# A change to a kernel

A Trainium2 kernel in raw Bass. Each change is traced through the code before it is run; then its result is given, and at the end why.

## The inputs

From the reference program:

~~~python
D_MODEL = 1024
BATCH = 1
SEQ = 512
DEPTH = 1
GRID_W = 64
CTX_LEN = 256
DN_HEADS = 4
DN_DK = 128
DN_DV = 128
DN_QK = DN_HEADS * DN_DK
DN_WIDTH = DN_HEADS * DN_DV
DN_CONV_DIM = 2 * DN_QK + DN_WIDTH
SHORT_CONV = 7
CHUNK = 64
CF_CH = 512
CF_K = 31
D_MIX = DN_WIDTH + CF_CH
OFF_Z = DN_CONV_DIM
OFF_BA = OFF_Z + DN_WIDTH
OFF_CF = OFF_BA + 4 * DN_HEADS
D_IN = OFF_CF + 2 * CF_CH
N_EXPERTS = 64
TOP_K = 6
N_GROUPS = 8
TOPK_GROUPS = 4
D_EXPERT = 256
D_SHARED = 256
ROUTED_SCALE = 2.5
MOE_BLOCK = 128
EPS = 1e-6
DEPTH_2 = 2
N_MIXERS = 2
N_RWKV = (DEPTH_2 + N_MIXERS - 1) // N_MIXERS
N_MLA = DEPTH_2 // N_MIXERS
NORM_EPS = 1e-6
RWKV_HEAD = 64
RWKV_HEADS = D_MODEL // RWKV_HEAD
DECAY_LORA = 64
ICLR_LORA = 64
GN_EPS = 64e-5
N_DIR = 2
MLA_HEADS = 16
QK_NOPE = 64
QK_ROPE = 32
V_HEAD = 64
Q_LORA = 384
KV_LORA = 256
MLA_GATE = MLA_HEADS * V_HEAD
MLA_IN = Q_LORA + KV_LORA + QK_ROPE + MLA_GATE
ROPE_THETA = 10000.0
Q_BLOCK = 128
_drawn_inputs = setup_inputs
def setup_inputs(seed=0):
    out = dict(first_inputs(seed))
    for name, value in second_inputs(seed + 1).items():
        if name != "x":
            out[name + "_2"] = value
    return out
def setup_inputs(seed=0):
    import zlib
    import numpy as np
    out = dict(_drawn_inputs(seed))
    spreads = {}
    factors = {'ctx': 3.147,
     'c_ctx': 4.871,
     'g_mix': 3.051,
     'dn_norm_g': 3.258,
     'cf_ln_g': 3.809,
     'cf_ln_b': 4.56,
     'g_final': 2.72,
     'norm_g_2': 3.564,
     'rwkv_w1_2': 8.0,
     'rwkv_w2_2': 8.0,
     'rwkv_a0_2': 8.0,
     'rwkv_k_k_2': 3.235,
     'rwkv_k_a_2': 3.672,
     'rwkv_lnx_g_2': 7.849,
     'rwkv_lnx_b_2': 8.0,
     'mla_q_norm_g_2': 8.0,
     'mla_w_qb_2': 3.534,
     'mla_kv_norm_g_2': 8.0}
    for name, (base, spread) in spreads.items():
        noise = np.random.default_rng([zlib.crc32(name.encode()), seed]).standard_normal(out[name].shape)
        drawn = base * np.exp(spread * noise) if base else spread * noise
        out[name] = jnp.asarray(drawn.astype(out[name].dtype))
    for name, factor in factors.items():
        out[name] = (out[name] * factor).astype(out[name].dtype)
    return out
~~~

## The kernel

This version passes the check below. Parts that the changes do not touch are left out, as marked.

~~~python
from contextlib import ExitStack, contextmanager
import concourse.bass as bass
from concourse import mybir
F32 = mybir.dt.float32
ALU = mybir.AluOpType
ACT = mybir.ActivationFunctionType
AX = mybir.AxisListType
P = 128
D = 1024
KD = D // P
TC, TX = 256, 512
NT = (TC + TX) // P
JC = TC // P
JX = TX // P
TT = TC + TX
# ... lines 16 to 32 left out
def sbuf(nc, name, shape, dtype):
    USED[name] = USED.get(name, 0) + 1
    return nc.sbuf_tensor(f"{name}_{USED[name]}", shape, dtype)
def held(nc, stack, names):
    return {n: stack.enter_context(nc.semaphore("held_" + n)) for n in names.split()}
@contextmanager
def phase(nc, names, before=None, later=None):
    with ExitStack() as own:
        by_name = {n: own.enter_context(nc.semaphore(n)) for n in names.split()}
# ... lines 42 to 68 left out
MASK_NAMES = ["ident", "ones", "strF", "incF", "strB", "incB", "cumF", "cumB"]
# ... lines 70 to 73 left out
TOKEN_COL = SLOT_COL + NE
SUM_COL = TOKEN_COL + 6 * JX
CONST_COLS = SUM_COL + 2
RC = 32
FA_, FR_, FB_, FK_ = range(4)
SCAN_TILES = (tuple(range(NT)), tuple(range(JC))[::-1] + tuple(range(JC, NT))[::-1])
PAIR_COL = CONST_COLS
# ... lines 81 to 85 left out
def constants():
    import numpy as np
    t = np.arange(P)
    s_, t_ = t[:, None], t[None, :]
    out = np.zeros((P, ALL_COLS), np.float32)
# ... lines 91 to 94 left out
    put(2, s_ < t_)
    put(3, s_ <= t_)
    put(4, s_ > t_)
    put(5, s_ >= t_)
    put(6, (s_ <= t_).astype(np.float32) - (s_ < P // 2))
    put(7, (s_ >= t_).astype(np.float32) - (s_ >= P // 2))
    out[:, MIX_COL + 0] = t < P // 2
    out[:, MIX_COL + 1] = t >= P // 2
    out[:, MIX_COL + 2] = t >= P // 2
    out[:, MIX_COL + 3] = t < P // 2
# ... lines 105 to 111 stand in the diff
        out[:, at:at + 2 * HD + RC] = 1
        out[:, at + HD:at + HD + RC] = (u < s) if d == 0 else (u > s)
        at += 2 * HD + RC
        out[:, at:at + RC + HD] = 1
        out[:, at:at + RC] = (s <= u) if d == 0 else (s >= u)
    out[:, LANE_COL:FUTURE_COL] = np.triu(np.ones((RC, RC)), 1).reshape(1, -1)
    out[:, IOTA_COL:IOTA_COL + P] = np.arange(P)
    out[:, IOTA_COL + P:ALL_COLS] = np.arange(P) * SLOTS
    e = np.arange(RC + 1)[None, :]
    for d in range(2):
# ... lines 122 to 125 left out
    out[:, EYE_COL:IOTA_COL] = t[:, None] % HD == np.arange(HD)[None, :]
# ... lines 127 to 135 left out
    pos = np.arange(TX)
    inv = 1.0 / (10000.0 ** (np.arange(0, half, 2, dtype=np.float32) / half))
    ang = np.concatenate([(pos // GRID_W)[:, None] * inv, (pos % GRID_W)[:, None] * inv], -1)
    cos, sin = np.cos(ang.astype(np.float32)).T, np.sin(ang.astype(np.float32)).T
    for at in (0, 64):
        out[at:at + 32, ROPE_COL:ROPE_COL + TX] = np.concatenate([cos, cos])
        out[at:at + 32, ROPE_COL + TX:ROPE_COL + 2 * TX] = np.concatenate([-sin, sin])
        out[at + 32:at + 64, ROPE_COL:ROPE_COL + TX] = np.concatenate([-sin, sin])
    return out
def rows_of(spec):
    at, where = 0, {}
# ... lines 147 to 158 left out
WCH = 512
RING = 3
class Stream:
    NAMES = " mw0 mw1 mw2 m_bias m_part m_evac m_added m_sum m_row "
    def __init__(self, K, S, buf, items, banks, ring=None):
        self.K, self.S, self.items, self.N = K, S, items, len(items)
        self.ring = buf("mod_ring", [P, min(RING, self.N), KD, WCH]) if ring is None else ring
        self.sums = buf("mod_sums", [P, 2, WCH])
        self.row = buf("mod_row", [2, self.N * WCH])
        self.parts, self.total = banks
        self.w_in = (S["mw0"], S["mw1"], S["mw2"])
    def load_bias(self, sp):
        for c, (_, _, b, n) in enumerate(self.items):
            src = b[n * WCH:(n + 1) * WCH].rearrange("(a n) -> a n", a=1)
            sp.dma_start(self.row[0:2, c * WCH:(c + 1) * WCH], src.broadcast_to([2, WCH])).then_inc(self.S["m_bias"], 16)
    def load(self, sp, c):
        if c >= RING:
            sp.wait_ge(self.S["m_part"], c - RING + 1)
        _, w, _, n = self.items[c]
        sp.dma_start(self.ring[:, c % RING, :, :], w.rearrange("(p k) n -> p k n", k=KD)[:, :, n * WCH:(n + 1) * WCH])\
            .then_inc(self.w_in[c % RING], 16)
    def part(self, pe, c):
        pe.wait_ge(self.w_in[c % RING], 16 * (c // RING + 1))
# ... lines 182 to 190 stand in the diff
        if c >= 2:
            act.wait_ge(self.S["m_sum"], c - 1)
        act.activation(self.sums[:, c % 2, :], self.K.bank[self.parts][:, :], ACT.Copy).then_inc(self.S["m_evac"], 1)
    def add_bias_of(self, pool, c):
        pool.wait_ge(self.S["m_evac"], c + 1)
        own = self.sums[0:2, c % 2, :]
        pool.tensor_tensor(own, own, self.row[0:2, c * WCH:(c + 1) * WCH], ALU.add).then_inc(self.S["m_added"], 1)
    def add_bias(self, pool):
        pool.wait_ge(self.S["m_bias"], 16 * self.N)
        for c in range(self.N):
            self.add_bias_of(pool, c)
    def sum(self, pe, c):
# ... lines 203 to 205 left out
        pe.matmul(self.K.bank[self.total][0:2, :], self.K.const[:, SUM_COL:SUM_COL + 2], self.sums[:, c % 2, :],
# ... lines 207 to 211 left out
def columns_mm(pe, K, bank, row, offs):
    for n, off in enumerate(offs):
        for k in range(KD):
            mm = pe.matmul(bank[:, (n * KD + k) * 2:(n * KD + k) * 2 + 2], row[0:2, off + k * P:off + (k + 1) * P],
                           K.ident[0:2, 0:2], start=True, stop=True)
# ... lines 217 to 227 left out
def opening(K, I, vecs, inv):
# ... lines 229 to 247 left out
    with ExitStack() as c, phase(nc, names) as (block, S):
        buf = lambda name, shape: c.enter_context(sbuf(nc, name, shape, F32))
# ... lines 250 to 254 left out
        def _(sp):
            vectors_in(sp, I, vec, S["vec_in"])
            M.load_bias(sp)
            for n in range(RING):
                M.load(sp, n)
            sp.dma_start(K.const[:, :], I["consts"][:, 0:CONST_COLS]).then_inc(S["consts_in"], 16)
# ... lines 261 to 264 left out
            for where, rows, dst in ((WHERE_A, rows_a, ra), (WHERE_B, rows_b, rb)):
                for name, src in rows.items():
                    sp.dma_start(dst[where[name]:where[name] + src.shape[0], :], src).then_inc(S["rows_in"], 16)
                    n += 1
            M.load(sp, RING)
# ... lines 270 to 300 left out
        def _(pe):
# ... lines 302 to 309 left out
            pe.transpose(K.bank[0][:, 0:N_A], ra[:, :], K.ident[0:N_A, 0:N_A])
            pe.transpose(K.bank[2][:, 0:N_C], rc[:, :], K.ident[0:N_C, 0:N_C])
            pe.transpose(K.bank[1][:, 0:N_B], rb[:, :], K.ident[0:N_B, 0:N_B]).then_inc(S["turned"], 1)
# ... lines 313 to 333 left out
def norm_turn(K, tiles, gain, shift, known, ahead=None, room=()):
    nc = K.nc
    N, ctx = len(tiles), [n for n, j in enumerate(tiles) if j < JC]
    names = "xn_v xn_a turned evac_v evac_a"
    with ExitStack() as c, phase(nc, names) as (block, S):
        xn = list(room)[:N]
        if len(xn) < N:
            own = c.enter_context(sbuf(nc, "norm_xn", [P, N - len(xn), D], F32))
            xn += [own[:, n, :] for n in range(N - len(xn))]
        parts = [(k, 1) for k in range(KD) if ctx] + [(k, 0) for k in range(KD)]
# ... lines 344 to 346 left out
        def source(k, is_ctx):
            if is_ctx:
                return K.bank[k // 2][:, (k % 2) * TC:(k % 2 + 1) * TC], K.hT[:, k, 0:TC]
            return K.bank[x_bank(k)][:, :], K.hT[:, k, TC:TT]
# ... lines 351 to 355 left out
        def _(act):
            for n in range(1, N, 2):
                act.activation(xn[n], K.X[:, tiles[n], :], ACT.Copy, scale=known[:, n:n + 1]).then_inc(S["xn_a"], 1)
            for k, r in parts:
# ... lines 360 to 365 left out
        def _(dve):
            for n in range(0, N, 2):
                dve.tensor_scalar(xn[n], K.X[:, tiles[n], :], known[:, n:n + 1], None, ALU.mult).then_inc(S["xn_v"], 1)
            for k, r in parts:
# ... lines 370 to 375 left out
        def _(pe):
            def ready(n):
                pe.wait_ge(S["xn_a"] if n % 2 else S["xn_v"], n // 2 + 1)
            for n in ctx:
                ready(n)
                for k in range(KD):
                    at = (k % 2) * TC + n * P
                    tr = pe.transpose(K.bank[k // 2][:, at:at + P], xn[n][:, k * P:(k + 1) * P], K.ident)
                    if n == ctx[-1]:
                        tr.then_inc(S["turned"], 1)
            for k in range(KD):
                if ctx and x_bank(k) < 4:
                    pe.wait_ge(S["evac_v"] if x_bank(k) % 2 else S["evac_a"], x_bank(k) // 2 * 2 + 2)
                for q, n in enumerate(range(len(ctx), N)):
                    if k == 0:
                        ready(n)
                    tr = pe.transpose(K.bank[x_bank(k)][:, q * P:(q + 1) * P], xn[n][:, k * P:(k + 1) * P], K.ident)
                tr.then_inc(S["turned"], 1)
UC, UX = TC + 2 * (TAPS // 2), TX + 2 * (TAPS // 2)
# ... lines 395 to 397 left out
MIXER_SEMS = " ".join(f"w_in{i}" for i in range(RING))
def load_mixer(K, I, sp, W, n):
    off, cols = MIXER_LOADS[n]
    w = I["w_in"][0].rearrange("(k p) n -> p k n", p=P)
    sp.dma_start(K.wring[:, n % RING, :, 0:cols], w[:, :, off:off + cols]).then_inc(W[f"w_in{n % RING}"], 16)
def mixer_inputs(K, I, C, zT, cfa, cfs, ba, W):
    nc = K.nc
    loads = MIXER_LOADS
    names = ("pads mm_x mm_c qkv_out conv_x conv_c silu_done plain_out ba_turned ba_out "
             + "tap_c tap_x")
    NU = 3
# ... lines 409 to 415 stand in the diff
        def _(sp):
            for n in range(RING, len(loads)):
                sp.wait_ge(S["mm_x"], 4 * (n - RING + 1))
                load_mixer(K, I, sp, W, n)
        @block.tensor
        def _(pe):
            for f in range(NQKV + n_plain):
                n, m = divmod(f, 4)
                if m == 0:
                    pe.wait_ge(w_in[n % RING], 16 * (n // RING + 1))
                if f >= 4:
                    if f - 4 < NQKV:
                        pe.wait_ge(S["qkv_out"], f - 3)
                    else:
                        pe.wait_ge(S["plain_out"], f - 3 - NQKV)
                if f < NQKV:
                    for k in range(KD):
                        mm = pe.matmul(K.bank[2 * (f % 4) + 1][:, 0:TC], K.wring[:, n % RING, k, m * P:(m + 1) * P],
                                       K.hT[:, k, 0:TC], start=(k == 0), stop=(k == KD - 1))
                    mm.then_inc(S["mm_c"], 1)
                for k in range(KD):
                    mm = pe.matmul(K.bank[2 * (f % 4)][:, :], K.wring[:, n % RING, k, m * P:(m + 1) * P],
                                   K.hT[:, k, TC:TT], start=(k == 0), stop=(k == KD - 1))
                mm.then_inc(S["mm_x"], 1)
# ... lines 440 to 453 stand in the diff
            for a, b in ((0, PAD), (PAD + TC, UC), (UC, UC + PAD), (UC + PAD + TX, UC + UX)):
                pool.memset(U[:, :, a:b], 0.0).then_inc(S["pads"], 1)
        @block.scalar
        def _(act):
            def silu(f):
                act.wait_ge(S["conv_c"], f + 1)
                act.wait_ge(S["conv_x"], f + 1)
                act.activation(C[:, f, :], C[:, f, :], ACT.Silu).then_inc(S["silu_done"], 1)
            for f in range(NQKV):
                if f >= NU:
                    act.wait_ge(S["conv_c"], f - NU + 1)
# ... lines 465 to 467 left out
                act.activation(U[:, f % NU, PAD:PAD + TC], K.bank[2 * (f % 4) + 1][:, 0:TC], ACT.Copy)
                act.activation(U[:, f % NU, UC + PAD:UC + PAD + TX], K.bank[2 * (f % 4)][:, :], ACT.Copy)\
                    .then_inc(S["qkv_out"], 1)
                if f >= 2:
                    silu(f - 2)
            for f in range(NQKV - 2, NQKV):
                silu(f)
            for m in range(n_plain):
                f = NQKV + m
                act.wait_ge(S["mm_x"], f + 1)
                which, q = divmod(m, NCF)
# ... lines 479 to 486 stand in the diff
            tap_done = (S["tap_c"], S["tap_x"])
            for f in range(NQKV):
                dve.wait_ge(S["qkv_out"], f + 1)
                for tap in range(TAPS):
                    col = WHERE_B["dn_conv_w"] + tap * NQKV + f
                    wt = K.colB[:, col:col + 1]
                    for seg, (u0, c0, n, done) in enumerate(((0, 0, TC, S["conv_c"]), (UC, TC, TX, S["conv_x"]))):
                        src, dst = U[:, f % NU, u0 + tap:u0 + tap + n], C[:, f, c0:c0 + n]
                        if tap == 0:
                            ins = dve.tensor_scalar(dst, src, wt, None, ALU.mult)
                        else:
                            dve.wait_ge(tap_done[seg], f * (TAPS - 1) + tap)
                            ins = dve.scalar_tensor_tensor(out=dst, in0=src, scalar=wt, in1=dst,
# ... lines 500 to 506 stand in the diff
    names = ("sq_done sum_done len_done inv_done turned_a turned_b out_a out_b par_in a_step d_step sums scaled "
             "sel_a sel_set wide_mm wide_out" + Stream.NAMES)
    with ExitStack() as c, phase(nc, names) as (block, S):
        buf = lambda name, shape: c.enter_context(sbuf(nc, name, shape, F32))
        M = Stream(K, S, buf, [(vecs[0], I["w_mod"][0], I["b_mod"][0], n) for n in (10, 11)], (4, 5))
        sel = buf("row_selector", [2, 2, P])
        sq, ln, nk = buf("qk_sq", [P, N, TT]), buf("qk_len", [P, N, NT]), buf("qk_inv", [P, N, NT])
        par, ea = buf("gate_par", [P, 2, 2, H1]), buf("gate_ea", [P, 2, H1])
        a, b, r, g, gl, t = (buf("gate_" + n, [P, 2, NT, H1]) for n in ("a", "b", "r", "g", "gl", "t"))
        sources = [C[:, H1 + n, :] for n in range(2 * H1)]
        into = [Ktok[:, h, :, :] for h in range(H1)] + [Vtok[:, h, :, :] for h in range(H1)]
        by_tile = lambda f: nk[:, f:f + H1, :].rearrange("p h j -> p j h")
        both = by_tile(H1).unsqueeze(1).broadcast_to([P, 2, NT, H1])
# ... lines 520 to 532 left out
        def _(pe):
            for n, src in enumerate(sources):
                for lo, hi, bank, turned, out in ((0, 4, 0, S["turned_a"], S["out_a"]), (4, NT, 1, S["turned_b"], S["out_b"])):
                    if n >= 2:
                        pe.wait_ge(out, n - 1)
                    for j in range(lo, hi):
                        tr = pe.transpose(K.bank[2 * (n % 2) + bank][:, (j - lo) * P:(j - lo + 1) * P],
                                          src[:, j * P:(j + 1) * P], K.ident)
                    tr.then_inc(turned, 1)
# ... lines 542 to 565 left out
        def _(act):
# ... lines 567 to 593 left out
            for d in range(2):
                step(act.activation(G["beta"][:, d, :, :], ba[:, :, d * 8:d * 8 + 4], ACT.Sigmoid))
# ... lines 596 to 603 left out
        def _(dve):
# ... lines 605 to 612 left out
            for d in range(2):
                dt = par[:, 1, d:d + 1, :].broadcast_to([P, NT, H1])
                ins = dve.tensor_tensor(a[:, d, :, :], ba[:, :, d * 8 + 4:d * 8 + 8], dt, ALU.add)
# ... lines 616 to 648 left out
def conformer(K, I, vecs, cfa, cfs, cfT):
# ... lines 650 to 652 left out
    with ExitStack() as c, phase(nc, names) as (block, S):
        buf = lambda name, shape: c.enter_context(sbuf(nc, name, shape, F32))
        M = Stream(K, S, buf, [(vecs[0], I["w_mod"][0], I["b_mod"][0], n) for n in range(4, 10)], (4, 5))
        sel = buf("row_selector", [2, 2, P])
        y = c.enter_context(sbuf(nc, "cf_glu", [P, NCF, TX], F32))
        z = c.enter_context(sbuf(nc, "cf_conv", [P, NCF, TX], F32))
        rms = c.enter_context(sbuf(nc, "cf_rms", [P, TX], F32))
        inv = c.enter_context(sbuf(nc, "cf_inv", [P, TX], F32))
# ... lines 661 to 755 left out
def delta_blocks(K, C, G, O, St, LT, IT, QE, lane_in, lane_out):
# ... lines 757 to 761 left out
    with ExitStack() as c, phase(nc, names) as (block, S):
        buf = lambda name, shape: c.enter_context(sbuf(nc, "db_" + name, shape, F32))
# ... lines 764 to 775 left out
        KK_, QK_, RG_, RB_ = (0, 1), (2, 3), (4, 5), (6, 7)
# ... lines 777 to 780 left out
        def _(sp):
            for n, (j, d) in enumerate(units):
                sp.wait_ge(S["lt_out"], n + 1)
                for b in range(B):
                    r = slice(b * RC, (b + 1) * RC)
# ... lines 786 to 822 left out
        def _(pe):
            def rows(j):
                for d in range(2):
# ... lines 826 to 829 left out
                    for h in range(H1):
                        tr = pe.transpose(K.bank[RG_[d]][:, h * P:(h + 1) * P], column("cumg", d, j, h), K.ident)
                    tr.then_inc(rows_mm[d], 1)
                for d in range(2):
                    if j:
                        pe.wait_ge(S["be_out"], 2 * (j - 1) + d + 1)
                    for h in range(H1):
                        tr = pe.transpose(K.bank[RB_[d]][:, h * P:(h + 1) * P], column("bn", d, j, h), K.ident)
                    tr.then_inc(rows_mm[d], 1)
# ... lines 839 to 925 left out
def delta_states(K, Ktok, Vtok, G, O, St, LT, IT, QE, lane_out):
# ... lines 927 to 931 left out
    with ExitStack() as c, phase(nc, names) as (block, S):
        buf = lambda name, shape: c.enter_context(sbuf(nc, "ds_" + name, shape, F32))
# ... lines 934 to 937 left out
        at = lambda bank, h: bank[:, h * P:(h + 1) * P]
# ... lines 939 to 947 left out
        def _(sp):
            for i in range(N):
                for d in range(2):
                    sp.wait_ge(S["z_zero"], nth(i, d))
                    for b in range(B):
                        r = slice(b * RC, (b + 1) * RC)
# ... lines 954 to 985 left out
        def _(pe):
            def turn(i, d):
# ... lines 988 to 991 left out
                for h in range(H1):
                    mm = pe.transpose(at(K.bank[A_[d]], h), Z[:, i % 2, d, h, :], K.ident)
# ... lines 994 to 1145 left out
def output_projection(K, srcT, w, gates, tiles, first_col, L, wb, delta=None, final=None):
    nc = K.nc
    with ExitStack() as c, phase(nc, "mm_done gated added sq_done v_step rms_done turned head_out g_in x_sq x_rms x_step normed stored", L) as (block, S):
        t = c.enter_context(sbuf(nc, "wo_gated", [P, 2, 512], F32))
        w_in = (S["wo_in0"], S["wo_in1"])
        units = [(n, j) for n in range(2) for j in tiles]
        N = len(tiles)
        xs = c.enter_context(sbuf(nc, "wo_stats", [P, 3, NT], F32))
# ... lines 1154 to 1158 left out
        if delta:
            O, nq, free = delta
            sq = free[:, :, :, :].rearrange("p h j n -> p (h j n)")[:, 0:JX * H1 * DK].rearrange("p (j n) -> p j n", j=JX)
            st = c.enter_context(sbuf(nc, "dr_stats", [P, 3, JX * H1], F32))
# ... lines 1163 to 1165 left out
            def _(act):
# ... lines 1167 to 1169 left out
                for i, j in enumerate(tiles):
# ... lines 1171 to 1174 left out
        if final:
            g, out = final
            gb = c.enter_context(sbuf(nc, "wo_gain", [P, D], F32))
            spare = c.enter_context(sbuf(nc, "wo_junk", [P, D], F32))
            @block.scalar
            def _(act):
                for i, j in enumerate(tiles):
# ... lines 1182 to 1186 left out
        def _(sp):
            for n in range(1 if final else 0, 2):
                load_out(w, sp, L, wb, n)
            if final:
                sp.dma_start(gb[:, :], g.partition_broadcast(P)).then_inc(S["g_in"], 16)
                for i, j in enumerate(tiles):
# ... lines 1193 to 1196 left out
        def _(pe):
            if delta:
                pe.wait_ge(S["v_step"], 6)
                for h in range(H1):
                    for j in range(JX):
                        tr = pe.transpose(K.bank[4 + h][:, j * P:(j + 1) * P], O[:, j, h * DK:(h + 1) * DK], K.ident)
                    tr.then_inc(S["turned"], 1)
# ... lines 1204 to 1213 left out
        def _(dve):
# ... lines 1215 to 1230 left out
            def norm(i):
# ... lines 1232 to 1235 left out
                x = K.X[:, tiles[i], :]
# ... lines 1237 to 1270 left out
class NextMods:
    SEMS = "vec_in vec_zero mod_silu sh_in" + Stream.NAMES
    def __init__(self, K, I, Wb, H):
        flat = Wb[:, 1:AT_ONCE, :, :].rearrange("p s w n -> p (s w n)")
        ring = flat[:, 0:RING * KD * WCH].rearrange("p (r k n) -> p r k n", r=RING, k=KD)
        at, self.H = RING * KD * WCH, H
        sums = flat[:, at:at + 2 * WCH].rearrange("p (a n) -> p a n", a=2)
        row = flat[0:2, at + 2 * WCH:at + 8 * WCH]
# ... lines 1279 to 1281 left out
        self.M = Stream(K, H, lambda name, shape: place[name],
                        [(self.silu, I["mod_w_2"][0], I["mod_b_2"][0], n) for n in range(6)], (4, 5), ring)
# ... lines 1284 to 1291 left out
def router(K, I, wt, kept, R, rw, bias, mods, Wb, shared):
    nc, M = K.nc, mods.M
    with ExitStack() as c, phase(nc, "mm_done sig_done v_step", R, mods.H) as (block, S):
        buf = lambda name, shape: c.enter_context(sbuf(nc, "rt_" + name, shape, F32))
# ... lines 1296 to 1301 left out
        def _(sp):
            for n in range(1, RING):
# ... lines 1304 to 1309 left out
        def _(pool):
            pool.memset(mods.silu, 0.0).then_inc(S["vec_zero"], 1)
            pool.wait_ge(S["m_bias"], 16 * M.N)
            for n in range(RING):
                M.add_bias_of(pool, n)
        @block.tensor
        def _(pe):
            pe.wait_ge(S["in_done"], 48)
            for j in range(JX):
                for k in range(KD):
                    mm = pe.matmul(K.bank[0][:, j * NE:(j + 1) * NE], K.hT[:, k, TC + j * P:TC + (j + 1) * P],
# ... lines 1321 to 1323 left out
            for n in range(RING):
# ... lines 1325 to 1327 left out
            M.sum(pe, RING - 1)
        @block.scalar
        def _(act):
# ... lines 1331 to 1337 left out
            for n in range(RING):
# ... lines 1339 to 1341 left out
            M.to_row(act, RING - 1)
# ... lines 1343 to 1389 left out
def dispatch(K, wt, kept, w_of, extra, order, h_rows, idx, to_row, Wb, src, acc, mods, next_mods, gate_rows, steps, Hg, G):
# ... lines 1391 to 1395 left out
    with ExitStack() as c, phase(nc, names, mods.H, G) as (block, S):
        buf = lambda name, shape, dt=F32: c.enter_context(sbuf(nc, "dp_" + name, shape, dt))
        pos, fits, run, m, pr, slot = (buf(n, [P, JX, NE]) for n in ("pos", "fits", "run", "m", "pr", "slot"))
        to_f = buf("to", [P, TOP_K, JX])
        cnt, more, upto, away, near = (buf(n, [P, NE]) for n in ("cnt", "more", "upto", "away", "near"))
        key, beats, rank, base, halves, room, over, at_rank = (
            buf(n, [P, NE]) for n in ("key", "beats", "rank", "base", "halves", "room", "over", "at_rank"))
        own = buf("own", [P, 2])
# ... lines 1404 to 1417 left out
        def _(pe):
# ... lines 1419 to 1430 left out
            M.part(pe, RING)
# ... lines 1432 to 1435 left out
            for n in range(RING + 1, M.N):
# ... lines 1437 to 1439 left out
            for j in range(JX):
# ... lines 1441 to 1443 left out
                for k in range(KD):
                    tr = pe.transpose(K.bank[2 + 4 * (j % 2) + k // 4][:, (k % 4) * P:(k % 4 + 1) * P],
                                      K.hT[:, k, TC + j * P:TC + (j + 1) * P], K.ident)
                tr.then_inc(S["h_mm"], 1)
# ... lines 1448 to 1453 left out
            for m in range(2):
# ... lines 1455 to 1462 left out
                for w in range(2):
                    for k in range(KD):
                        mm = pe.matmul(K.bank[up_bank[m][w]][:, :],
                                       Wb[:, 0, w, k * DE + m * P:k * DE + (m + 1) * P],
                                       K.hT[:, k, TC:TT], start=(k == 0), stop=(k == KD - 1))
# ... lines 1468 to 1482 left out
        def _(act):
            M.evac(act, RING)
            for n in range(RING + 1, M.N):
# ... lines 1486 to 1505 left out
        def _(sp):
            for n in range(RING, M.N):
# ... lines 1508 to 1526 left out
        def _(pool):
            for n in range(RING, M.N):
# ... lines 1529 to 1537 left out
        def _(dve):
# ... lines 1539 to 1542 left out
            step.put(dve.scalar_tensor_tensor(out=own[0:NE, 0:1], in0=K.const[0:NE, TOKEN_COL:TOKEN_COL + 1],
# ... lines 1544 to 1547 left out
            dve.tensor_scalar(beats[0:NE, :], key[0:NE, :], own[0:NE, 0:1], None, ALU.is_lt).then_inc(S["beaten"], 1)
# ... lines 1549 to 1552 left out
            step(dve.tensor_scalar(own[0:NE, 1:2], K.bank[1][0:NE, COUNT_COL + 1:COUNT_COL + 2], float(HOME), None, ALU.mult))
            dve.tensor_scalar(at_rank[0:NE, :], first[0:NE, :], own[0:NE, 1:2],
# ... lines 1555 to 1585 left out
            step(dve.tensor_scalar(number[:, :, :], K.const[:, TOKEN_COL:SUM_COL].rearrange("p (k j) -> p k j", j=JX),
# ... lines 1587 to 1642 left out
def turn_rows(pe, K, Hg, banks):
    for k in range(KD):
        tr = pe.transpose(K.bank[banks[k // 4]][:, (k % 4) * P:(k % 4 + 1) * P], Hg[:, k::KD], K.ident)
    return tr
def gate_and_up(pe, bank, XT, groups):
    for k in range(KD):
        for W, at, n in groups:
# ... lines 1650 to 1652 left out
def turn_act(pe, K, bank, a):
    for m in range(2):
        tr = pe.transpose(bank[:, m * P:(m + 1) * P], a[:, m::2], K.ident)
    return tr
def down_half(pe, bank, aT, groups, h):
    for m in range(2):
        for W, at, n in groups:
# ... lines 1660 to 1693 left out
def all_experts(K, B, idx, to_row, h_rows, ys, order, src, G):
# ... lines 1695 to 1698 left out
    with phase(nc, names, G) as (block, S):
# ... lines 1700 to 1704 left out
        T_, U_, A_, Y_ = (0, 1), (2, 3), 4, (5, 6)
# ... lines 1706 to 1850 left out
def further_experts(K, B, cols, idx, to_row, h_rows, ys, q, owners):
    nc = K.nc
    names = "gu0 gu1 dn0 dn1 cols_set got0 got1 turned xt_a xt_b up_done silu_done act_done at_mm at_done down_done y_a y_b st0 st1"
    with phase(nc, names) as (block, S):
        Wb, Hg, XT, act_, aT, sg, yb = B
        gu, dn, got, st = ([S[n + "0"], S[n + "1"]] for n in ("gu", "dn", "got", "st"))
        T_, U_, A_, Y_ = (0, 1), (2, 3), 4, (5, 6)
        at = [[2 * p + n for n in range(2)] for p in range(2)]
# ... lines 1859 to 1958 left out
def combine(K, I, acc, ys, w_of, spare, inv):
# ... lines 1960 to 1963 left out
    with ExitStack() as c, phase(nc, names) as (block, S):
        buf = lambda name, shape: c.enter_context(sbuf(nc, name, shape, F32))
# ... lines 1966 to 1968 left out
        def _(sp):
            for n, (j, h) in enumerate(LOADS):
                k = slice(h * TOP_K // 2, (h + 1) * TOP_K // 2)
# ... lines 1972 to 2031 left out
def mixture(K, I, scratch):
# ... lines 2033 to 2038 left out
    with ExitStack() as c:
        sb = lambda name, shape, dt=F32, s=c: s.enter_context(sbuf(nc, name, shape, dt))
# ... lines 2041 to 2048 left out
        spare = K.hT[:, :, :].rearrange("p k t -> p (k t)")
# ... lines 2050 to 2098 left out
def rwkv_heads(K, I, rw, fm, lane_in, lane_out, Dg, bonus, tokens, H, E, wr, w2):
    nc = K.nc
    CH, CT, NC = P // RC, KD, TT // RC
    SEGS = ((0, 512), (512, TT))
# ... lines 2103 to 2106 left out
    with ExitStack() as c, phase(nc, names, H) as (block, S):
        buf = lambda name, shape: c.enter_context(sbuf(nc, "rh_" + name, shape, F32))
# ... lines 2109 to 2114 left out
        sums, C = buf("sums", [P, TT]), buf("upto", [P, NC, RC + 1])
# ... lines 2116 to 2123 left out
        lanes_at = lambda n: flat(K.hT)[:, n * RC * RC:(n + 1) * RC * RC].rearrange("p (s t) -> p s t", t=RC)
        lin, wk, lm = (lanes_at(0), lanes_at(1)), (lanes_at(2), lanes_at(3)), lanes_at(4)
        pr = [flat(K.hT)[:, 5 * RC * RC + n * RC * RC // 4:5 * RC * RC + (n + 1) * RC * RC // 4] for n in range(2)]
# ... lines 2127 to 2129 left out
        own = (slice(1, RC + 1), slice(0, RC))
        before = (slice(0, RC), slice(1, RC + 1))
# ... lines 2132 to 2208 left out
        def _(pe):
            def heads_of_two(ct, part):
                s = ct % 2
                if part == "k":
# ... lines 2213 to 2216 left out
                    for b, (t0, t1) in enumerate(SEGS):
                        if ct and b:
                            pe.wait_ge(S["a_out"], 4 * ct)
                        for k in range(KD):
                            mm = pe.matmul(K.bank[b][:, 0:t1 - t0], rk_w(s)[:, 1, k, :], lerp[:, 0, k, t0:t1],
                                           start=(k == 0), stop=(k == KD - 1))
                        mm.then_inc(S["k_mm"], 1)
                elif part == "hs":
# ... lines 2225 to 2228 left out
                    for b, (t0, t1) in ((7, SEGS[0]), (3, SEGS[1])):
                        at = 256 * (b == 3)
                        mm = pe.matmul(K.bank[b][:, at:at + t1 - t0], K.const[:, MIX_COL + 4:SLOT_COL], SQ[:, t0:t1],
                                       start=True, stop=True)
                    mm.then_inc(S["hs_mm"], 1)
                elif part in ("w", "a"):
# ... lines 2235 to 2244 left out
                    for seg, (t0, t1) in enumerate(SEGS):
                        for d in range(2):
                            ks = slice(d * LORA, (d + 1) * LORA)
                            out = low_rank_at(d, seg)
                            mm = pe.matmul(out, w2[ks, s, n, :], low[ks, t0:t1], start=True, stop=True)
                    mm.then_inc(S["w_mm"] if n == 0 else S["a_mm"], 1)
                else:
# ... lines 2252 to 2256 left out
                    t0, t1 = SEGS[seg]
                    for k in range(KD):
                        mm = pe.matmul(K.bank[2 + seg][:, 0:t1 - t0], rk_w(s)[:, 0, k, :], lerp[:, 1, k, t0:t1],
                                       start=(k == 0), stop=(k == KD - 1))
                    mm.then_inc(S["r_mm"], 1)
            def cross(ct):
                pe.wait_ge(S["a_out"], 4 * (ct + 1))
                pe.wait_ge(S["f_ab"], 4 * (ct + 1))
                for n, (i, d, j) in enumerate(units):
                    for ch in range(CH):
                        at = j * P + ch * RC
                        for q in range(2):
                            r = slice(q * HD, (q + 1) * HD)
# ... lines 2270 to 2278 left out
            for a in range(2):
                if a:
                    pe.wait_ge(S["lerped"], 1 + a)
                for k in range(KD):
                    if a == 0:
                        pe.wait_ge(S["lerp_k"], k + 1)
                    for b, (t0, t1) in enumerate(SEGS):
                        mm = pe.matmul(K.bank[4 + 2 * a + b][:, 0:t1 - t0], w1[:, a, k, :], lerp[:, a, k, t0:t1],
# ... lines 2287 to 2289 left out
                if a == 0:
                    pe.wait_ge(S["par_in"], 16 * 7)
                    pe.transpose(K.bank[0][:, 0:7 * KD], rows[:, :], K.ident[0:7 * KD, 0:7 * KD]).then_inc(S["par_mm"], 1)
# ... lines 2293 to 2327 left out
        def _(act):
# ... lines 2329 to 2338 left out
            def sigmoids(ct, dst, base, mm, out):
                act.wait_ge(mm, ct + 1)
                for d in range(2):
                    for seg, (t0, t1) in enumerate(SEGS):
                        src = low_rank_at(d, seg)
                        act.activation(dst[:, d, t0:t1], src, ACT.Sigmoid, bias=par[:, base + d, ct:ct + 1])\
                            .then_inc(out, 1)
            for a in range(2):
                for b, (t0, t1) in enumerate(SEGS):
                    act.wait_ge(S["lora_mm"], 2 * a + b + 1)
                    act.activation((tw, ta)[a][:, t0:t1], K.bank[4 + 2 * a + b][:, 0:t1 - t0],
                                   (ACT.Tanh, ACT.Copy)[a]).then_inc(S["lora_out"], 1)
            act.wait_ge(S["par_out"], 1)
            for ct in range(CT):
                if ct:
                    act.wait_ge(S["f_ab"], 4 * ct)
                for seg, (t0, t1) in enumerate(SEGS):
                    act.wait_ge(S["k_mm"], 2 * ct + seg + 1)
                    src = K.bank[seg][:, 0:t1 - t0]
                    act.activation(KK[:, t0:t1], src, ACT.Copy, scale=par[:, KK_P, ct:ct + 1]).then_inc(S["kk_out"], 1)
                    act.activation(Kb[:, t0:t1], src, ACT.Copy).then_inc(S["k_out"], 1)
# ... lines 2360 to 2415 left out
        def _(dve):
            step = Chain(dve, S["v"])
            lane = Chain(dve, S["lane_step"])
            h = K.hT
# ... lines 2420 to 2425 left out
            for t0, t1 in ((0, TC), (TC, TT)):
                dve.tensor_copy(xx[:, :, t0:t0 + 1], h[:, :, t0 + 1:t0 + 2])
                dve.tensor_copy(xx[:, :, t1 - 1:t1], h[:, :, t1 - 2:t1 - 1]).then_inc(S["edges"], 1)
            dve.wait_ge(S["edges"], 2)
            for k in range(KD):
                for t0, t1 in ((0, TC), (TC, TT)):
                    dve.tensor_tensor(xx[:, k, t0 + 1:t1 - 1], h[:, k, t0:t1 - 2], h[:, k, t0 + 2:t1], ALU.add)\
# ... lines 2433 to 2445 left out
            for q in range(2):
                r = slice(q * HD, (q + 1) * HD)
# ... lines 2448 to 2452 left out
            def features(ct):
# ... lines 2454 to 2458 left out
                for b, (t0, t1) in ((7, SEGS[0]), (3, SEGS[1])):
                    at = 256 * (b == 3)
                    dve.tensor_scalar(SQ[:, t0:t1], K.bank[b][:, at:at + t1 - t0], 1e-24, 1.0, ALU.max, ALU.mult)\
                        .then_inc(S["ss_out"], 1)
                for d in range(2):
# ... lines 2464 to 2468 left out
                    for n in range(2):
                        part = slice(n * TT // 2, (n + 1) * TT // 2)
# ... lines 2471 to 2509 left out
                for d in range(2):
                    dve.tensor_tensor(chunks(F[:, d, FB_, :]), chunks(A[:, d, :]), E[:, d, 1, :, own[d]], ALU.mult)\
# ... lines 2512 to 2515 left out
                for d in range(2):
                    step.put(dve.tensor_tensor(chunks(F[:, d, FK_, :]), chunks(SG[:, d, :]), E[:, d, 1, :, own[d]], ALU.mult))
# ... lines 2518 to 2520 left out
                for d in range(2):
                    ins = dve.tensor_tensor(chunks(F[:, d, FR_, :]), chunks(R[:, :]), E[:, d, 0, :, own[d]], ALU.mult)
# ... lines 2523 to 2565 left out
def rwkv_scan(K, I, rw, Y, fm, lane_out, Dg):
# ... lines 2567 to 2571 left out
    with ExitStack() as c, phase(nc, names) as (block, S):
        buf = lambda name, shape: c.enter_context(sbuf(nc, "rs_" + name, shape, F32))
# ... lines 2574 to 2588 left out
        E_, O_ = slice(0, HD), slice(HD, P)
        vside = (slice(HD, HD + RC), slice(RC, HD))
        sside = (slice(HD + RC, P), slice(0, RC))
# ... lines 2592 to 2594 left out
        def _(sp):
            def load(u, half):
                i, d, j = units[u]
                g = 8 * u + 4 * half
                ks, hs = slice(4 * half, 4 * half + 4), slice(8 * half, 8 * half + 8)
# ... lines 2600 to 2612 left out
                for ch in range(CH):
                    rs = slice(ch * RC, (ch + 1) * RC)
# ... lines 2615 to 2626 left out
            def store(u, q):
                d, j, b = units[u][1], units[u][2], (CH * u + q) // 2
                sp.wait_ge(S["y_out"], b + 1)
                for m in range(2):
                    t0 = j * P + chunk(u, q - 1 + m) * RC
                    for hg in range(2):
                        at = (2 * m + hg) * RC
                        sp.dma_start(Y[d, t0:t0 + RC, hg * 512:(hg + 1) * 512], yb[at:at + RC, b % 2, :])\
# ... lines 2635 to 2654 left out
        def _(pool):
            pool.memset(TB[:, :, :], 0.0).then_inc(S["zeroed"], 1)
            pool.memset(AM[:, :, :], 0.0).then_inc(S["zeroed"], 1)
            for u in range(N):
                for half in range(2):
# ... lines 2660 to 2662 left out
                    ks = slice(4 * half, 4 * half + 4)
# ... lines 2664 to 2776 left out
        def _(dve):
# ... lines 2778 to 2816 left out
            dve.tensor_copy(every(RI[:, :, :, :])[:, :, RC:W], wide(slice(0, P))).then_inc(S["preset"], 1)
# ... lines 2818 to 2879 left out
def rwkv_readout(K, I, rw, Y, bonus, tokens, gate_rows):
# ... lines 2881 to 2883 left out
    with ExitStack() as c, phase(nc, names) as (block, S):
        buf = lambda name, shape: c.enter_context(sbuf(nc, "ro_" + name, shape, F32))
# ... lines 2886 to 2896 left out
        T_, M_ = (0, 1), ((2, 3), (4, 5))
        xs = buf("token_stats", [P, 2, NT])
        @block.sync
        def _(sp):
            def load(j):
                s, rows = j % 2, slice(j * P, (j + 1) * P)
# ... lines 2903 to 2944 left out
        def _(pe):
            def turn(j):
# ... lines 2947 to 2950 left out
                for k in range(KD):
                    tr = pe.transpose(K.bank[T_[k // 4]][:, (k % 4) * P:(k % 4 + 1) * P],
                                      y[:, j % 2, k * P:(k + 1) * P], K.ident)
                tr.then_inc(S["turned"], 1)
# ... lines 2955 to 3031 left out
        def _(dve):
# ... lines 3033 to 3058 left out
            def add(j, half):
                u, n = 2 * j + half, slice(half * 512, (half + 1) * 512)
# ... lines 3061 to 3084 left out
def rwkv_layer(K, I, scratch, dbg):
    nc = K.nc
    rw, Y = scratch["rwkv"], scratch["y"]
    with ExitStack() as c:
        sb = lambda name, shape, s=c: s.enter_context(sbuf(nc, name, shape, F32))
        Dg, bonus = sb("rwkv_decay", [P, 2, KD, TT // RC]), sb("rwkv_bonus", [P, KD, NT, 2])
        fm, lane_in, lane_out = scratch["features"], scratch["lane_in"], scratch["lane_out"]
        with ExitStack() as c2:
            K.hT = sb("hT", [P, KD, TT], c2)
# ... lines 3094 to 3113 left out
def mla_inputs(K, I, qc, kvc, ssq, gT, kT, L, ws, pool_):
# ... lines 3115 to 3117 left out
    with ExitStack() as c, phase(nc, names, L) as (block, S):
# ... lines 3119 to 3173 left out
        def _(dve):
# ... lines 3175 to 3184 left out
            for h, r in enumerate((slice(NOPE, QK), slice(0, ROPE))):
                for s in range(2):
                    dve.tensor_copy(kT[r, s, h, 0:TC], K.bank[2][r, 0:TC]).then_inc(S["pe_out"], 1)
# ... lines 3188 to 3190 left out
                for s in range(2):
                    dve.tensor_tensor(kT[r, s, h, TC:TT], t[r, 0, :], t[r, 1, :], ALU.add).then_inc(S["pe_out"], 1)
# ... lines 3193 to 3203 left out
def mla_latents(K, I, qc, kvc, ssq, qcT, kvT, A):
# ... lines 3205 to 3207 left out
    with ExitStack() as c, phase(nc, "mean rms_done inv_done normed turned out") as (block, S):
# ... lines 3209 to 3236 left out
        def _(pe):
            for u, (which, j) in enumerate(units):
# ... lines 3239 to 3241 left out
                for k in range((NQ, NKV)[which]):
                    tr = pe.transpose(K.bank[u % 4][:, k * P:(k + 1) * P], (qc, kvc)[which][:, j, k * P:(k + 1) * P],
                                      K.ident)
                tr.then_inc(S["turned"], 1)
def attention(K, I, qcT, kvT, gT, kT, oT, pool_, A, L):
# ... lines 3247 to 3251 left out
    with ExitStack() as c, phase(nc, names, A) as (block, S):
# ... lines 3253 to 3288 left out
        def _(pe):
# ... lines 3290 to 3335 left out
            def turn(p, n):
# ... lines 3337 to 3342 left out
                for qt in range(4):
                    tr = pe.transpose(K.bank[4 + g % 2][:, qt * P:(qt + 1) * P],
                                      Pm[:, p % 2, 4 * h + qt, kt * P:(kt + 1) * P], K.ident)
                tr.then_inc(S["turned"], 1)
# ... lines 3347 to 3485 left out
                K.hT = sb("hT", [P, KD, TT], c3)
# ... lines 3487 to 3501 left out
def build(nc, I, out, scratch, dbg=None, stop=None):
    USED.clear()
    K = Kernel()
    K.nc = nc
# ... lines 3506 to 3508 left out
        K.const = sb("const", [P, CONST_COLS])
        K.colA, K.colB = sb("param_cols_a", [P, N_A]), sb("param_cols_b", [P, N_B])
        K.colC = sb("param_cols_c", [P, N_C])
        K.eps, K.one, K.gneps = sb("eps", [P, 1]), sb("one", [P, 1]), sb("gneps", [P, 1])
        K.X = sb("tokens", [P, NT, D])
        K.mods = sb("mod_cols", [P, 2, 2, KD, 2])
        K.gate = sb("mod_gate", [P, 2, D])
        K.next_mods = sb("next_mods", [P, 2, KD, 2])
        K.inv = sb("token_inv", [P, NT])
        K.psum = c.enter_context(nc.psum_tensor("psum", [P, 8 * 512], F32))
        K.bank = [K.psum[:, i * 512:(i + 1) * 512] for i in range(8)]
        part = lambda n: K.const[:, n * P:(n + 1) * P]
        K.ident, K.ones = part(0), part(1)
        K.inc, K.cum = (part(3), part(5)), (part(6), part(7))
        by4 = lambda ap: ap.unsqueeze(1).broadcast_to([P, 4, P])
        K.ident4 = by4(K.ident)
        K.incl4, K.strict4 = (by4(part(3)), by4(part(5))), (by4(part(2)), by4(part(4)))
        K.mask2 = [K.const[:, n * P:(n + 2) * P].rearrange("p (b t) -> p b t", b=2) for n in (2, 4)]
        K.before = part(2)
        K.zeros = sb("zeros", [P, NE])
        K.cos = [K.const[at:at + 32, ROPE_COL:ROPE_COL + TX] for at in (64, 0)]
        K.sin = [K.const[at:at + 32, ROPE_COL + TX:ROPE_COL + 2 * TX] for at in (64, 0)]
        K.same_head = K.const[:, MIX_COL + 4:SLOT_COL].unsqueeze(1).broadcast_to([P, 2, P])
        K.cross = [[by4(K.const[:, CROSS_COL + (d * LEVELS + n) * P:CROSS_COL + (d * LEVELS + n + 1) * P])
                    for n in range(LEVELS)] for d in range(2)]
# ... lines 3534 to 3547 left out
    if dbg is None or name not in dbg:
# ... lines 3549 to 3554 left out
def first_model(K, I, scratch, dbg, stop):
    nc = K.nc
    cols = lambda name, n, off=0: K.colA[:, WHERE_A[name] + off:WHERE_A[name] + off + n]
    with ExitStack() as c1:
# ... lines 3559 to 3565 left out
        with ExitStack() as c:
            C = sb("conv_out", [P, NQKV, TT], c)
            ba = sb("ba", [P, NT, 16], c)
# ... lines 3569 to 3571 left out
                    K.hT = sb("hT", [P, KD, TT], c3)
# ... lines 3573 to 3582 left out
            O = sb("delta_out", [P, JX, H1 * DK], c)
# ... lines 3584 to 3606 left out
        K.hT = c.enter_context(sbuf(nc, "hT", [P, KD, TT], F32))
# ... lines 3608 to 3635 left out
~~~

## The check

Each version is built for the chip and then run in the instruction-level simulator with its race detector on. The run must end, and the outputs must be finite and agree with the reference within bounds. A version can fail by a data race, a semaphore race, a deadlock, NaN or inf, wrong values, a read of memory that it has not written, or a refusal by the build. The simulator fills memory that was never written with NaN and refuses most reads of bytes that still belong to an earlier tile.

## Change 1, to the kernel above

~~~diff
--- before.py
+++ after.py
@@ -105,7 +105,7 @@
     out[:, MIX_COL + 4:SLOT_COL] = (s_ // HD == t_ // HD)
     out[:, SLOT_COL:TOKEN_COL] = np.arange(NE) * HOME
     out[:, TOKEN_COL:SUM_COL] = np.arange(SUM_COL - TOKEN_COL) * P + t[:, None]
-    out[:, SUM_COL:CONST_COLS] = t[:, None] % 64 == np.arange(2)[None, :]
+    out[:, SUM_COL:CONST_COLS] = t[:, None] % RC == np.arange(2)[None, :]
     s, u = t[:, None] % RC, np.arange(RC)[None, :]
     for d in range(2):
         at = PAIR_COL + d * (LANE_COL - PAIR_COL) // 2
@@ -182,9 +182,9 @@
         if c:
             pe.wait_ge(self.S["m_evac"], c)
         for k in range(KD):
-            at = 64 * (k % 2)
-            mm = pe.matmul(self.K.bank[self.parts][at:at + 64, :], self.items[c][0][:, k, :],
-                           self.ring[:, c % RING, k, :], start=(k < 2), stop=(k >= KD - 2))
+            at = RC * (k % 4)
+            mm = pe.matmul(self.K.bank[self.parts][at:at + RC, :], self.items[c][0][:, k, 0:RC],
+                           self.ring[:, c % RING, k, :], start=(k < 4), stop=(k >= KD - 4))
         mm.then_inc(self.S["m_part"], 1)
     def evac(self, act, c):
         act.wait_ge(self.S["m_part"], c + 1)
@@ -409,7 +409,7 @@
     with ExitStack() as c, phase(nc, names, W) as (block, S):
         w_in = (S["w_in0"], S["w_in1"], S["w_in2"])
         U = c.enter_context(sbuf(nc, "conv_in", [P, NU, UC + UX], F32))
-        baT = c.enter_context(sbuf(nc, "baT", [16, TT], F32))
+        baT = c.enter_context(sbuf(nc, "baT", [P, 2 * P], F32))
         PAD = TAPS // 2
         n_plain = NCF * 3
         @block.sync
@@ -440,14 +440,16 @@
             n = len(loads) - 1
             pe.wait_ge(w_in[n % RING], 16 * (n // RING + 1))
             pe.wait_ge(S["plain_out"], n_plain)
-            for b0, t0, t1 in ((0, 0, TC), (1, TC, TT)):
-                for k in range(KD):
-                    mm = pe.matmul(K.bank[b0][0:16, 0:t1 - t0], K.wring[:, n % RING, k, 0:16], K.hT[:, k, t0:t1],
-                                   start=(k == 0), stop=(k == KD - 1))
+            for k in range(KD):
+                tiles = K.hT[:, k, :].rearrange("p (j t) -> p j t", t=P)
+                for g in range(4):
+                    mm = pe.matmul(K.bank[0][g * RC:(g + 1) * RC, 0:P * len(range(g, NT, 4))]
+                                   .rearrange("p (j t) -> p j t", t=P), K.wring[:, n % RING, k, 0:RC],
+                                   tiles[:, g::4, :], start=(k == 0), stop=(k == KD - 1))
             mm.then_inc(S["mm_x"], 1)
             pe.wait_ge(S["plain_out"], n_plain + 2)
-            for j in range(NT):
-                tr = pe.transpose(K.bank[2][:, j * 16:(j + 1) * 16], baT[:, j * P:(j + 1) * P], K.ident[0:16, 0:16])
+            pe.transpose(K.bank[2][:, 0:P], baT[:, 0:P], K.ident[:, :])
+            tr = pe.transpose(K.bank[2][:, P:P + 2 * RC], baT[0:2 * RC, P:2 * P], K.ident[0:2 * RC, 0:2 * RC])
             tr.then_inc(S["ba_turned"], 1)
         @block.gpsimd
         def _(pool):
@@ -479,8 +481,8 @@
                 dst, func = ((zT, ACT.Silu), (cfa, ACT.Copy), (cfs, ACT.Sigmoid))[which]
                 act.activation(dst[:, q, :], K.bank[2 * (f % 4)][:, :], func).then_inc(S["plain_out"], 1)
             act.wait_ge(S["mm_x"], NQKV + n_plain + 1)
-            act.activation(baT[:, 0:TC], K.bank[0][0:16, 0:TC], ACT.Copy).then_inc(S["plain_out"], 1)
-            act.activation(baT[:, TC:TT], K.bank[1][0:16, :], ACT.Copy).then_inc(S["plain_out"], 1)
+            act.activation(baT[:, 0:P], K.bank[0][:, 0:P], ACT.Copy).then_inc(S["plain_out"], 1)
+            act.activation(baT[0:2 * RC, P:2 * P], K.bank[0][0:2 * RC, P:2 * P], ACT.Copy).then_inc(S["plain_out"], 1)
         @block.vector
         def _(dve):
             dve.wait_ge(S["pads"], 4)
@@ -500,7 +502,8 @@
                                                            op0=ALU.mult, op1=ALU.add)
                         ins.then_inc(done if tap == TAPS - 1 else tap_done[seg], 1)
             dve.wait_ge(S["ba_turned"], 1)
-            dve.tensor_copy(ba, K.bank[2][:, 0:NT * 16].rearrange("p (j n) -> p j n", n=16)).then_inc(S["ba_out"], 1)
+            dve.tensor_copy(ba, K.bank[2][:, 0:NT * RC].rearrange("p (j n) -> p j n", n=RC)[:, :, 0:16])\
+                .then_inc(S["ba_out"], 1)
 def between(K, I, vecs, C, Ktok, Vtok, ba, G):
     nc = K.nc
     N, W = 2 * H1, NT * H1
~~~

### Trace

1. The hunks in order.
- `constants`: the two `SUM_COL` selector columns change from `t % 64` to `t % RC` (RC = 32).
- `Stream.part`: four groups of 32 partitions, `at = RC * (k % 4)`, in bank `parts`; lhsT cut to `[:, k, 0:RC]`; `start=(k < 4)`, `stop=(k >= KD - 4)`.
- `baT`: from `[16, 768]` to `[128, 256]`.
- `mixer_inputs`, PE: the ba matmuls all write bank 0 by quadrant `g`, lhsT `wring[..., 0:RC]` instead of `0:16`, rhs `tiles[:, g::4, :]`; two transposes into bank 2 replace six.
- ScalarE: two copies from bank 0 into `baT`, both still incrementing `plain_out`.
- DVE: `ba` is copied from bank 2 with a stride of 32, first 16 columns.

2. `Stream.part` by hand, KD = 8. k=0..3 write partitions 0, 32, 64, 96 with start true; k=4..7 write the same four ranges with start false, stop true. Does a later start clear an open group's bits? The Trainium skill, page "PSUM — Partial Sum Buffer", states that a first matmul clears bits over its bank only on the quadrants it writes, and that groups in different quadrants of one bank are independent. Each group owns one quadrant, so k=4 adds onto k=0, and k=7 onto k=3. All 128 partitions and 512 columns are written, so `act.activation(self.sums[:, c % 2, :], self.K.bank[self.parts][:, :], ACT.Copy)` reads only written PSUM.

3. The sum. The old selector took rows 0, 64 into column 0 and rows 1, 65 into column 1: the meaningful lhsT columns are 0 and 1. These lie inside `0:RC`. The new selector takes rows 0, 32, 64, 96 and 1, 33, 65, 97, which hold k pairs (0,4), (1,5), (2,6), (3,7): all eight k once. The bias is added to `self.sums[0:2, c % 2, :]` only, rows 0 and 1, so it enters once. The lhsT slice is a subset of the 64 columns read before, so no new bytes are read. `TOKEN_COL:SUM_COL` is untouched. The Stream values hold.

4. Tile positions. The Trainium skill, page "TensorE: Matmul & The Clock Gate", allows output start partitions 0/32/64/96 and states that matmuls start and end in program order, so `mm.then_inc(self.S["m_part"], 1)` on k=7 covers all eight. The contraction stays 128 rows, one row tile, so the four writers are column tiles on disjoint partitions of one bank, which is permitted.

5. The ba matmuls, shapes. NT = 6. `range(g, NT, 4)`: g=0 gives tiles 0, 4; g=1 gives 1, 5; g=2 gives 2; g=3 gives 3. Output widths are 256, 256, 128, 128 columns, within one bank. `tiles[:, g::4, :]` has counts 2, 2, 1, 1, matching. The step between tiles is 512 elements along the partition row, legal. At k=0 each g starts its own quadrant; k=1..7 accumulate. The written region: quadrants 0, 1 columns 0:256, quadrants 2, 3 columns 0:128.

6. Bank 0 reuse. `pe.wait_ge(S["plain_out"], n_plain)` precedes the writes and covers every earlier ScalarE read of the plain banks. `mm_x` is incremented on the last matmul (k=7, g=3), and `act.wait_ge(S["mm_x"], NQKV + n_plain + 1)` guards both copies. The copies read `bank[0][:, 0:P]` and `bank[0][0:64, 128:256]`, exactly the region of step 5. `baT[64:128, 128:256]` is never written; the second transpose reads `baT[0:2 * RC, P:2 * P]` only, so it is never read either.

7. Transposes. `pe.wait_ge(S["plain_out"], n_plain + 2)` covers both copies. The first gives bank 2 columns 0:128, column g·32+m holding feature m of tile g. The second gives columns 128:192, tiles 4 and 5. So column j·32+m belongs to tile j for j = 0..5, and `rearrange(n=RC)[:, :, 0:16]` picks features 0..15 in tile order. Both transposes read from partition 0; nothing accumulates afterwards, so cleared bits do no harm. `ba_turned` sits on the second. `baT` shrinks from 3072 to 1024 bytes per partition. The layout is consistent.

8. The widened weight read. The new lhsT is `K.wring[:, n % RING, k, 0:RC]` with `n = len(loads) - 1`. Its load is `sp.dma_start(K.wring[:, n % RING, :, 0:cols], ...)`. `MIXER_LOADS` is left out; the ba block has `4 * DN_HEADS` = 16 columns and the old code read `0:16`. Who writes columns 16:32 if cols is 16? The PE loop takes four 128-column slices per load, `m * P:(m + 1) * P`, so the earlier loads fill 512 columns. With NQKV = 1536/128 = 12 and n_plain = 4·3 = 12, f runs to 23, loads 0..5 are full, and the ba load is n = 6, slot 6 % 3 = 0. Slot 0 was filled by load 0 and then load 3, under the same name `K.wring`. Columns 16:32 thus hold finite weights of load 3, written memory of the same tensor.

9. Is that read ordered against its writer? Load 3 is issued after `sp.wait_ge(S["mm_x"], 4)` and increments `w_in0` to 32. PE waits at f = 12: `pe.wait_ge(w_in[0], 16 * (3 // 3 + 1))` = 32, long before the ba matmuls. Load 6 is issued after `mm_x >= 16`, and PE waits for `w_in0 >= 48` before k=0. No write to slot 0 is in flight at the read, whatever width load 6 has. A later writer of `K.wring` lies outside this phase, and the old reads of the same slot ended at the same program point.

10. Do the surplus outputs leak? lhsT columns 16:32 yield output rows 16:32 of each quadrant: finite products of weights with `hT`, the same kind the plain path forms at f = 12. After the transpose they sit in columns j·32+16..31, which the DVE copy skips. A transpose does not mix columns, and the values are finite anyway.

11. Neighbours and counts. Two copies still give `plain_out` n_plain+2; one `mm_x` and one `ba_turned` increment remain. No wait was removed. Bank 1 is no longer used here. Bank 2 was last read at f = 21 by ScalarE (2·(21 % 4) = 2), covered by `plain_out >= n_plain`. The DVE copy reads one PSUM input, fp32, after `ba_turned`, while ScalarE has finished with PSUM in this phase.

12. Weighing. No fault follows from the printed lines. The riskiest new access is `K.wring[:, n % RING, k, 0:RC]`, reading 16 columns beyond the ba weights; it is closed by load 3 having filled slot 0 and by `pe.wait_ge(w_in[n % RING], 16 * (n // RING + 1))`. Next come the interleaved quadrant groups in one bank, closed by the per-quadrant zero region. The version is expected to pass.

Verdict before the run: it passes the check (chance of passing: 82 in 100).

### Result

The version passed the check. It also gave the right result on a Trainium2 chip.

## Why change 1 passed

A near version failed with a data race:

~~~text
PsumBankConflict: PSUM bank conflict (core 0): PE WRITE(psum) and the earlier PE WRITE(psum) both use PSUM bank 2, partitions 0-31, and nothing orders them: the earlier instruction is PE instruction #425 and engine PE is only synchronized with PE instructions through #423. PSUM collision: two Tensor Engine matmuls from different row tiles (stationary operands at SBUF partitions 0 and 32, tiling mode 32x128) write the same PSUM bank quadrant (partitions 0-127 and 0-127) without ordering. The PE array runs different row tiles of one tiling mode concurrently; on trn2 this is NRT error 1004 (PSUM_COLLISION) at 4 or more fp32 columns per matmul and silently wrong sums at 1-2 columns.
[cut]
~~~

From that version to this one (the hunks that bear on the fault; one other is left out):

~~~diff
--- before.py
+++ after.py
@@ -443,14 +442,13 @@
             pe.wait_ge(S["plain_out"], n_plain)
             for k in range(KD):
-                for g, (j0, j1) in enumerate(BA_TILES):
-                    mm = pe.matmul(K.bank[0][g * RC:g * RC + 16, 0:(j1 - j0) * P], K.wring[:, n % RING, k, 0:16],
-                                   K.hT[:, k, j0 * P:j1 * P], start=(k == 0), stop=(k == KD - 1))
+                tiles = K.hT[:, k, :].rearrange("p (j t) -> p j t", t=P)
+                for g in range(4):
+                    mm = pe.matmul(K.bank[0][g * RC:(g + 1) * RC, 0:P * len(range(g, NT, 4))]
+                                   .rearrange("p (j t) -> p j t", t=P), K.wring[:, n % RING, k, 0:RC],
+                                   tiles[:, g::4, :], start=(k == 0), stop=(k == KD - 1))
             mm.then_inc(S["mm_x"], 1)
-            pe.wait_ge(S["plain_out"], n_plain + len(BA_TILES))
-            for g, (j0, j1) in enumerate(BA_TILES):
-                own = slice(g * RC, g * RC + 16)
-                for j in range(j0, j1):
-                    tr = pe.transpose(K.bank[2][:, j * 16:(j + 1) * 16], baT[own, (j - j0) * P:(j - j0 + 1) * P],
-                                      K.ident[own, own])
+            pe.wait_ge(S["plain_out"], n_plain + 2)
+            pe.transpose(K.bank[2][:, 0:P], baT[:, 0:P], K.ident[:, :])
+            tr = pe.transpose(K.bank[2][:, P:P + 2 * RC], baT[0:2 * RC, P:2 * P], K.ident[0:2 * RC, 0:2 * RC])
             tr.then_inc(S["ba_turned"], 1)
         @block.gpsimd
@@ -484,8 +482,6 @@
                 act.activation(dst[:, q, :], K.bank[2 * (f % 4)][:, :], func).then_inc(S["plain_out"], 1)
             act.wait_ge(S["mm_x"], NQKV + n_plain + 1)
-            for g, (j0, j1) in enumerate(BA_TILES):
-                own = slice(g * RC, g * RC + 16)
-                act.activation(baT[own, 0:(j1 - j0) * P], K.bank[0][own, 0:(j1 - j0) * P], ACT.Copy)\
-                    .then_inc(S["plain_out"], 1)
+            act.activation(baT[:, 0:P], K.bank[0][:, 0:P], ACT.Copy).then_inc(S["plain_out"], 1)
+            act.activation(baT[0:2 * RC, P:2 * P], K.bank[0][0:2 * RC, P:2 * P], ACT.Copy).then_inc(S["plain_out"], 1)
         @block.vector
         def _(dve):
@@ -507,5 +503,6 @@
                         ins.then_inc(done if tap == TAPS - 1 else tap_done[seg], 1)
             dve.wait_ge(S["ba_turned"], 1)
-            dve.tensor_copy(ba, K.bank[2][:, 0:NT * 16].rearrange("p (j n) -> p j n", n=16)).then_inc(S["ba_out"], 1)
+            dve.tensor_copy(ba, K.bank[2][:, 0:NT * RC].rearrange("p (j n) -> p j n", n=RC)[:, :, 0:16])\
+                .then_inc(S["ba_out"], 1)
 def between(K, I, vecs, C, Ktok, Vtok, ba, G):
     nc = K.nc
~~~

The weakest place was the pair of transposes into bank 2, with no wait between them. The rule is in the Trainium skill, page "PSUM — Partial Sum Buffer": different row tiles may not use one bank at once, different column tiles on disjoint partitions may. The message agrees with the page.

The near version transposed `baT[own, ...]` with `own = slice(g * RC, g * RC + 16)`, so its transposes started at SBUF partition `g * RC`, a different one for each group of `BA_TILES` (whose values are not printed), each writing partitions 0-127 of bank 2. The message names stationary operands at partitions 0 and 32, so the pair comes from groups g = 0 and g = 1.

The passing version transposes `baT[:, 0:P]` and `baT[0:2 * RC, P:2 * P]`, both from partition 0, so no second row position writes the bank. The same fact protected the six transposes of the original kernel, all with `K.ident[0:16, 0:16]`.

Here every one of the 128 rows transposed is written. `K.wring[:, n % RING, k, 0:RC]` fills whole quadrants of bank 0, and `[:, :, 0:16]` drops the surplus columns. The quadrant matmuls into bank 0 are column tiles over a 128-row contraction, which the rule allows.

The trace in hindsight. Step 7 held the deciding fact, "Both transposes read from partition 0", but never tested it against the row-tile rule; step 4 applied that rule only to `Stream.part`. Step 12 therefore ranked the weight read first and omitted bank 2. Steps 8 and 9 rested on the left-out `MIXER_LOADS`, `NQKV` and `NCF` for n = 6, slot 0 and the counts 32 and 48; step 3 inferred the lhsT columns from the old selector. The pass settles that columns 16:32 of the slot were written and that their read was ordered; it does not test whether their values are the right ones, since the surplus is dropped. The chip run gave the right result with four quadrant groups in one bank. The trace named no fault.

To carry over. When a change spreads data over 32-partition quadrants and then transposes or multiplies from it, list the SBUF start partition of every PE instruction that writes one PSUM bank. Writers from different row tiles of one tiling mode that share a PSUM bank quadrant need a wait or an explicit drain between them, since queue order does not protect them; separate banks or one row tile also serve.
